# A change to a kernel

A Trainium2 kernel in Tile. Each change is traced through the code before it is run; then its result is given, and at the end why.

## The inputs

From the reference program:

~~~python
D_MODEL = 1024
BATCH = 1
SEQ = 256
DEPTH = 2
N_MIXERS = 2
Q_BLOCK = 128
ROPE_THETA = 10000.0
NORM_EPS = 1e-6
DIFF_HEAD_DIM = 64
DIFF_HEADS = D_MODEL // (2 * DIFF_HEAD_DIM)
DIFF_QK_WIDTH = DIFF_HEADS * 2 * DIFF_HEAD_DIM
DIFF_V_DIM = 2 * DIFF_HEAD_DIM
DIFF_V_WIDTH = DIFF_HEADS * DIFF_V_DIM
MLA_NOPE = 128
MLA_ROPE = 64
MLA_QK_DIM = MLA_NOPE + MLA_ROPE
MLA_V = 128
MLA_HEADS = D_MODEL // MLA_V
MLA_Q_LORA = 3 * D_MODEL // 8
MLA_KV_LORA = D_MODEL // 4
MLA_A_WIDTH = MLA_Q_LORA + MLA_KV_LORA + MLA_ROPE
N_GROUPS = 8
EXPERTS_PER_GROUP = 8
N_EXPERTS = N_GROUPS * EXPERTS_PER_GROUP
TOP_K = 2
EXPERT_FF = D_MODEL // 4
DEPTH_2 = 1
HEAD_DIM = 64
N_HEADS_SWA = D_MODEL // (2 * HEAD_DIM)
N_KV_SWA = max(1, N_HEADS_SWA // 4)
N_HEADS_FOX = D_MODEL // (2 * HEAD_DIM)
WINDOW = 128
BLOCK = 128
D_FF = ((8 * D_MODEL // 3 + 127) // 128) * 128
CONV_WIDTH = 3
EPS = 1e-6
NEG = -1e30
Q_A = N_HEADS_SWA * HEAD_DIM
KV_A = N_KV_SWA * HEAD_DIM
F_B = N_HEADS_FOX
def setup_inputs(seed=0):
    out = dict(first_inputs(seed))
    for name, value in second_inputs(seed + 1).items():
        if name != "x":
            out[name + "_2"] = value
    return out
def setup_inputs(seed=0):
    import zlib
    import numpy as np
    out = dict(_drawn_inputs(seed))
    spreads = {}
    factors = {'diff_lambda_k2': 4.106,
     'mla_q_a_norm': 5.603,
     'mla_kv_a_norm': 2.992,
     'mla_q_norm': 7.694,
     'mla_k_norm': 5.313,
     'moe_b_group': 3.882,
     'moe_b_expert': 3.93,
     'b_ada_2': 3.371,
     'g_attn_2': 7.717,
     'b_f_2': 3.42,
     'sinks_2': 170.309,
     'g_mlp_2': 4.803,
     'conv_b_2': 8.0}
    for name, (base, spread) in spreads.items():
        noise = np.random.default_rng([zlib.crc32(name.encode()), seed]).standard_normal(out[name].shape)
        drawn = base * np.exp(spread * noise) if base else spread * noise
        out[name] = __import__('jax').numpy.asarray(drawn.astype(out[name].dtype))
    for name, factor in factors.items():
        out[name] = (out[name] * factor).astype(out[name].dtype)
    return out
~~~

## The kernel

This version passes the check below. Parts that the changes do not touch are left out, as marked.

~~~python
import math
from contextlib import ExitStack
import concourse.bass as bass
import concourse.tile as tile
from concourse import mybir
from concourse.bass import ds, ts
from concourse._compat import with_exitstack
F32 = mybir.dt.float32
F32R = mybir.dt.float32r
I32 = mybir.dt.int32
AF = mybir.ActivationFunctionType
ALU = mybir.AluOpType
AX = mybir.AxisListType
ET = mybir.EngineType
PSUM = bass.MemoryType.PSUM
P = 128
T = 2
D = 1024
KD = 8
EPS = 1e-6
NEG = -1e30
BIG = 1000.0
CAP = 32
REGIONS = 16
FF2 = 2816
NFF = 22
D_IN = 2312
C_ID, C_MASK, C_ROPE, C_US, C_UI, C_IOTA, C_DIST, C_N = 0, 128, 512, 768, 896, 1024, 1064, 1448
ROWS = (("attn_norm", 16), ("ffn_norm", 16), ("g_attn_2", 8), ("g_mlp_2", 8), ("c_2", 8), ("diff_subln", 1),
        ("mla_q_a_norm", 3), ("mla_kv_a_norm", 2), ("mla_q_nope", 1), ("mla_k_nope", 1))
BCS = (("lq1", 64), ("lk1", 64), ("lq2", 64), ("lk2", 64), ("dq", 64), ("dk", 64), ("mq", 64), ("mk", 64),
       ("rb0", 72), ("rb1", 72), ("bf", 8), ("sinks", 8))
def offsets(table):
    o, n = {}, 0
    for name, k in table:
        o[name] = n
        n += k
    return o, n
VR, NROWS = offsets(ROWS)
BC, NBC = offsets(BCS)
def dram(ap, offset, dims):
    return bass.AP(tensor=ap.tensor, offset=ap.offset + offset, ap=dims)
def view(t, shape):
    v = t[:, :math.prod(shape)]
    if len(shape) == 2:
        v = v.rearrange("p (a b) -> p a b", a=shape[0])
    elif len(shape) == 3:
        v = v.rearrange("p (a b c) -> p a b c", a=shape[0], b=shape[1])
    elif len(shape) == 4:
        v = v.rearrange("p (a b c d) -> p a b c d", a=shape[0], b=shape[1], c=shape[2])
    return v
class Regions:
    def __init__(self, nc, pool, plan):
        self.nc, self.pool, self.plan = nc, pool, plan
        self.free = list(range(REGIONS))
        self.keep = 0
        self.spare, self.turn = [], 0
        self.loaded = 0
        self.tiles = {}
    def _tile(self, i, dt):
        return self.pool.tile([P, 2048], dt, tag=f"R{i}", name=f"R{i}")
    def take(self, shape, dt=F32):
        i = self.free.pop(0)
        self.keep = max(0, self.keep - 1)
        return view(self._tile(i, dt), shape), i
    def give(self, *ids):
        self.free.extend(ids)
        self.fill()
    def pieces(self, n):
        if n:
            self.spare = [self.free.pop(0) for _ in range(n)]
            self.turn = n + 1
            self.keep = max(0, self.keep - n)
        else:
            ids, self.spare = self.spare, []
            self.give(*ids)
    def pair(self):
        n = len(self.spare)
        self.turn = (self.turn + 1) % (n + 2)
        return self._tile(self.spare[self.turn], F32R) if self.turn < n else None
    def want(self, n):
        self.keep = n
        self.fill()
    def fill(self):
        while self.loaded < len(self.plan) and len(self.free) > self.keep:
            key, shape, src = self.plan[self.loaded]
            i = self.free.pop(0)
            v = view(self._tile(i, F32), shape)
            if len(src) == 1:
                self.nc.sync.dma_start(v, src[0])
            else:
                for sub, s in src:
                    self.nc.sync.dma_start(v[sub], s)
            self.tiles[key] = (v, i)
            self.loaded += 1
    def get(self, key):
        return self.tiles[key][0]
    def done(self, *keys):
        for key in keys:
            self.free.append(self.tiles.pop(key)[1])
        self.fill()
def ada_pieces(part):
    if part < 2:
        return [(("ada", part, k), k, 1, 2048 * part, 2048) for k in range(8)]
    return [(("ada", part, k), k, 2, 1024 * part, 1024) for k in range(0, 8, 2)]
def ada_plan(a, add, parts):
    for s in parts:
        for key, k, nk, c0, n in ada_pieces(s):
            add(key, (nk, n), dram(a["w_ada_2"], k * P * 6144 + c0, [[6144, P], [P * 6144, nk], [1, n]]))
            yield
    while True:
        yield
def moe_plan(a, add, i):
    E1 = 1024 * 256
    every = slice(None)
    add(("wr", i), (8, 72),
        ((every, every, slice(0, 8)), dram(a["moe_w_group"], i * D * 8, [[8, P], [1024, 8], [1, 8]])),
        ((every, every, slice(8, 72)), dram(a["moe_w_expert"], i * D * 64, [[64, P], [8192, 8], [1, 64]])))
    def down(g):
        base = (i * 64 + 4 * g) * E1
        for c in range(4):
            h, k = divmod(c, 2)
            add(("moe", i, g, "d", c), (4, 512),
                dram(a["moe_w_down"], base + k * 1024 + h * 512, [[2048, P], [E1, 4], [1, 512]]))
    for g in range(16):
        base = (i * 64 + 4 * g) * E1
        for c in range(4):
            for nm, w in (("g", a["moe_w_gate"]), ("u", a["moe_w_up"])):
                add(("moe", i, g, nm, c), (4, 512), dram(w, base + c * 512, [[2048, P], [E1, 4], [1, 512]]))
            if c == 1 and g:
                down(g - 1)
    down(15)
def make_plan(a, stop):
    plan = []
    def add(key, shape, *src):
        plan.append((key, shape, src))
    def rows(name, w, ncol, k0, nk, c0, nc_):
        add(name, (nk, nc_), dram(w, k0 * P * ncol + c0, [[ncol, P], [P * ncol, nk], [1, nc_]]))
    for hf in range(2):
        for nm, base in (("q", 0), ("k", 1024), ("v", 2048)):
            for kh in range(2):
                rows(("diff", nm, hf, kh), a["diff_w_in"], 3072, 4 * kh, 4, base + 512 * hf, 512)
    ada = ada_plan(a, add, (0,))
    for _ in range(8):
        next(ada)
    for kh in range(4):
        rows(("diff_out", kh), a["diff_w_out"], 1024, 2 * kh, 2, 0, 1024)
    moe_plan(a, add, 0)
    for j, c0, n in ((1, 384, 320), (0, 0, 384)):
        for kh in range(2):
            rows(("mla_a", j, kh), a["mla_w_a"], 704, 4 * kh, 4, c0, n)
    for i in range(2):
        rows(("kvb", i), a["mla_w_kvb"], 2048, 0, 2, 1024 * i, 1024)
        for j in range(2):
            rows(("qb", 2 * i + j), a["mla_w_qb"], 1536, 0, 3, 384 * (2 * i + j), 384)
    for kh in range(4):
        rows(("mla_out", kh), a["mla_w_out"], 1024, 2 * kh, 2, 0, 1024)
    moe_plan(a, add, 1)
    w = a["w_in_2"]
    every = slice(None)
    ada = ada_plan(a, add, (1, 4))
    for kh in range(2):
        add(("mix", "kv", kh), (4, 264),
            ((every, every, slice(0, 256)),
             dram(w, 4 * kh * P * D_IN + 512, [[D_IN, P], [P * D_IN, 4], [1, 256]])),
            ((every, every, slice(256, 264)),
             dram(w, 4 * kh * P * D_IN + 2304, [[D_IN, P], [P * D_IN, 4], [1, 8]])))
    for nm, base in (("qa", 0), ("qb", 768), ("kb", 1280), ("vb", 1792)):
        for kh in range(2):
            rows(("mix", nm, kh), w, D_IN, 4 * kh, 4, base, 512)
            next(ada)
            next(ada)
    for kh in range(4):
        rows(("mix_out", kh), a["w_out_2"], 1024, 2 * kh, 2, 0, 1024)
    ada = ada_plan(a, add, (5,))
    for _ in range(4):
        next(ada)
    for i in range(11):
        rows(("up", 0, i), a["w_up_2"], 2 * FF2, 0, 8, 256 * i, 256)
        rows(("up", 1, i), a["w_up_2"], 2 * FF2, 0, 8, FF2 + 256 * i, 256)
        rows(("down", i), a["w_down_2"], 1024, 2 * i, 2, 0, 1024)
    ends = {1: ("diff_out", 3), 2: ("moe", 0, 15, "d", 3), 3: ("mla_out", 3), 4: ("moe", 1, 15, "d", 3),
            5: ("mix_out", 3)}
    if stop in ends:
        last = [i for i, pl in enumerate(plan) if pl[0] == ends[stop]][0]
        plan = plan[:last + 1]
    return plan
def staged(n, *stages):
    for step in range(n + len(stages) - 1):
        for s in reversed(range(len(stages))):
            if stages[s] is not None and 0 <= step - s < n:
                stages[s](step - s)
@with_exitstack
def tile_model(ctx: ExitStack, tc: tile.TileContext, a: dict, out: bass.AP, stop: int = 6):
    nc = tc.nc
    V, S, G, PE = nc.vector, nc.scalar, nc.gpsimd, nc.tensor
    cp = ctx.enter_context(tc.tile_pool(name="cp", bufs=1))
    sp = ctx.enter_context(tc.tile_pool(name="sp", bufs=1))
    rp = ctx.enter_context(tc.tile_pool(name="rp", bufs=1))
    pp = ctx.enter_context(tc.tile_pool(name="pp", bufs=1, space=PSUM))
    ctx.enter_context(tc.manual_schedule(engines={ET.SP}))
    def sb(shape, tag, bufs=1, dt=F32):
        return sp.tile(shape, dt, tag=tag, name=tag, bufs=bufs)
    def t2(shape):
        return view(sp.tile([P, 512], F32, tag="t2", name="t2", bufs=5), shape)
    def t15():
        return sp.tile([P, 384], F32, tag="t15", name="t15", bufs=8)
    def t1(shape, dt=F32):
        return view(sp.tile([P, 256], dt, tag="t1", name="t1", bufs=9), shape)
    def t4(shape, dt=F32):
        return view(sp.tile([P, 1024], dt, tag="t4", name="t4", bufs=4), shape)
    def phase(*shapes):
        room, o, out = sp.tile([P, 1152], F32, tag="phase", name="phase", bufs=1), 0, []
        for shape in shapes:
            out.append(view(room[:, o:], shape))
            o += math.prod(shape)
        assert o <= 1152
        return out
    def junk(shape):
        return view(sp.tile([P, 512], F32, tag="junk", name="junk", bufs=1), shape)
    def mm_ps():
        return pp.tile([P, 512], F32, tag="mm", name="mm", bufs=3)
    def ad_ps():
        return pp.tile([P, 512], F32, tag="ad", name="ad", bufs=1)
    turn = [0]
    def acc_ps(four):
        turn[0] = (turn[0] + 1) % 4
        return ad_ps() if four and turn[0] == 0 else mm_ps()
    def token_accs():
        return [[mm_ps(), mm_ps()], [mm_ps(), ad_ps()]]
    def sc_ps():
        return pp.tile([P, 512], F32, tag="sc", name="sc", bufs=2)
    def at_ps():
        return pp.tile([P, 512], F32, tag="at", name="at", bufs=2)
    x = cp.tile([P, T, D], F32, tag="x", name="x")
    for t in range(T):
        nc.sync.dma_start(x[:, t, :], dram(a["x"], t * P * D, [[D, P], [1, D]]))
    con = cp.tile([P, C_N], F32, tag="con", name="con")
# ... lines 239 to 241 left out
    bcs = cp.tile([P, NBC], F32, tag="bcs", name="bcs")
    ffng = cp.tile([P, 2, 8], F32, tag="ffng", name="ffng")
    reg = Regions(nc, rp, make_plan(a, stop))
    reg.want(REGIONS - 3)
    nc.sync.dma_start(con[:, C_MASK:C_N], a["c_pack"][:, C_MASK:C_N])
    nc.sync.dma_start(bcs, dram(a["p_bc"], 0, [[0, P], [1, NBC]]))
    nc.sync.dma_start(ffng, a["p_ffn"])
    reg.want(9)
    ident = con[:, C_ID:C_ID + P]
    cmask = con[:, C_MASK:C_MASK + 128]
# ... lines 252 to 257 left out
    def bc(name, n):
        return bcs[:, BC[name]:BC[name] + n]
    one = cp.tile([P, 1], F32, tag="one", name="one")
    V.memset(one, 1.0)
    ones = one.to_broadcast([P, P])
    def exp_log():
        S.preload_act_table_set("natural_log_exp_and_others")
# ... lines 265 to 267 left out
    vT = cp.tile([P, NROWS], F32, tag="vT", name="vT")
    V.tensor_copy(vT, pt[:, :NROWS])
    def vcol(nm, n, off=0):
        return vT[:, VR[nm] + off:VR[nm] + off + n]
    def rsqrt(y, u):
        shp = list(y.shape)
        a1 = sp.tile(shp, F32, tag="rs_a", name="rs_a", bufs=4)
        S.activation(a1, u, AF.Ln)
        S.activation(y, a1, AF.Exp, scale=-0.5)
        a2 = sp.tile(shp, F32, tag="rs_b", name="rs_b", bufs=4)
        V.tensor_tensor(a2, y, y, op=ALU.mult)
        V.scalar_tensor_tensor(a2, a2, -0.5, u, op0=ALU.mult, op1=ALU.mult)
        V.scalar_tensor_tensor(y, a2, 1.5, y, op0=ALU.add, op1=ALU.mult)
    def row_norm():
        ss = sb([P, T], "ms_ss", 2)
        S.activation(t4((D,)), x[:, 0, :], AF.Square, accum_out=ss[:, 0:1])
        V.tensor_tensor_reduce(out=t4((D,)), in0=x[:, 1, :], in1=x[:, 1, :], scale=1.0, scalar=0.0,
                               op0=ALU.mult, op1=ALU.add, accum_out=ss[:, 1:2])
        u = sb([P, T], "ms_u", 2)
        V.tensor_scalar(u, ss, 1.0 / D, EPS, op0=ALU.mult, op1=ALU.add)
        rs = sb([P, T], "rs", 2)
        rsqrt(rs, u)
        return u, rs
    fence = []
    def behind_fence():
        order = ExitStack()
        for ins in fence:
            order.enter_context(tc.issue_after(ins))
        return order
    def row_inverse(t):
        s = sb([P, 2], "ri_s", 2)
        for hf in range(2):
            S.activation(junk((512,)), x[:, t, ts(hf, 512)], AF.Square, accum_out=s[:, hf:hf + 1])
        u = sb([P, 1], "ri_u", 2)
        V.tensor_scalar(u, s[:, 0:1], 1.0 / D, EPS, op0=ALU.mult, op1=ALU.add)
        V.scalar_tensor_tensor(u, s[:, 1:2], 1.0 / D, u, op0=ALU.mult, op1=ALU.add)
        r = sb([P, 1], "ri_r", 2)
        rsqrt(r, u)
        return r
    def split(w):
        shape = tuple(w.shape[1:])
        room = reg.pair()
        if room is None:
            hi, lo = t4(shape, F32R), t4(shape, F32R)
        else:
            hi, lo = view(room[:, 0:1024], shape), view(room[:, 1024:2048], shape)
        with behind_fence():
            S.activation(hi, w, AF.Copy)
            V.tensor_tensor(lo, w, hi.bitcast(F32), op=ALU.subtract)
        return hi, lo
    def split_to(hi, lo, src, scale=None):
        if scale is None:
            first = S.activation(hi, src, AF.Copy)
            V.tensor_tensor(lo, src, hi.bitcast(F32), op=ALU.subtract)
        else:
            first = S.activation(hi, src, AF.Copy, scale=scale)
            V.scalar_tensor_tensor(lo, src, scale, hi.bitcast(F32), op0=ALU.mult, op1=ALU.subtract)
        return first.ins
    def mm3(acc, lt, rt, start, stop, **kw):
        PE.matmul(acc, lhsT=lt[0], rhs=rt[0], start=start, stop=False, **kw)
        PE.matmul(acc, lhsT=lt[0], rhs=rt[1], start=False, stop=False, **kw)
        PE.matmul(acc, lhsT=lt[1], rhs=rt[0], start=False, stop=stop, **kw)
    cs = cp.tile([P, 8], F32, tag="cs", name="cs")
    ca = vcol("c_2", 8)
    S.activation(cs, ca, AF.Exp, scale=-1.0)
    V.tensor_scalar(cs, cs, 1.0, None, op0=ALU.add)
    V.reciprocal(cs, cs)
    V.tensor_tensor(cs, cs, ca, op=ALU.mult)
    modT = cp.tile([P, 6, 8], F32, tag="modT", name="modT")
    garow = cp.tile([P, 512], F32, tag="garow", name="garow")
    class Ada:
        def __init__(self, *parts, room=ad_ps):
            self.todo = [(s, pc) for s in parts for pc in ada_pieces(s)]
            self.room = room
        def step(self, n=1):
            for s, (key, k0, nk, _, ncol) in self.todo[:n]:
                if k0 == 0:
                    self.acc = self.room()
                w, m = reg.get(key), ncol // 4
                with behind_fence():
                    for k in range(nk):
                        for j in range(4):
                            PE.matmul(self.acc[32 * j:32 * j + 32, 0:m],
                                      lhsT=cs[:, k0 + k:k0 + k + 1].to_broadcast([P, 32]),
                                      rhs=w[:, k, m * j:m * j + m], start=(k0 + k == 0), stop=(k0 + k == 7))
                reg.done(key)
                if k0 + nk == 8:
                    self.finish(s, m)
# ... lines 356 to 378 left out
        for hf in range(2):
# ... lines 380 to 388 left out
    def transposed(src, evac):
        for kp in range(4):
            pt = sc_ps() if kp % 2 else at_ps()
            for k2 in range(2):
                for t in range(T):
                    tr = PE.transpose(pt[:, 256 * k2 + 128 * t:256 * k2 + 128 * t + 128], src(t, 2 * kp + k2), ident)
            for k2 in range(2):
                evac(2 * kp + k2, pt[:, ts(k2, 256)])
        return tr.ins
    def gained_hT(src, gain, shift=None):
        hi, r0 = reg.take((KD, 256), F32R)
        lo, r1 = reg.take((KD, 256), F32R)
        def ev(k, ps):
            if shift is None:
                split_to(hi[:, k, :], lo[:, k, :], ps, gain[:, k:k + 1])
            else:
                m = t1((256,))
                V.tensor_scalar(m, ps, gain[:, k:k + 1], shift[:, k:k + 1], op0=ALU.mult, op1=ALU.add)
                split_to(hi[:, k, :], lo[:, k, :], m)
        return (hi, lo), (r0, r1), transposed(src, ev)
# ... lines 409 to 446 left out
    def add_to_x(accs, gate=None):
        for t in range(T):
            for hf in range(2):
                xs = x[:, t, ts(hf, 512)]
                if gate is None:
                    V.tensor_tensor(xs, xs, accs[t][hf], op=ALU.add)
                else:
                    tmp = t2((512,))
                    V.tensor_tensor(tmp, accs[t][hf], gate[hf], op=ALU.mult)
                    V.tensor_tensor(xs, xs, tmp, op=ALU.add)
    def rope_tables(rt, gq, gk):
        for i, nm in enumerate((gq, gk)):
            g = bc(nm, 64)
            for t in range(T):
                G.tensor_tensor(rt[:, i, t, 0, :], ropec[:, t, 0, :], g, op=ALU.mult)
                G.tensor_tensor(rt[:, i, t, 1, 0:32], ropec[:, t, 1, 0:32], g[:, 32:64], op=ALU.mult)
                G.tensor_tensor(rt[:, i, t, 1, 32:64], ropec[:, t, 1, 32:64], g[:, 0:32], op=ALU.mult)
    def rope(dst, src, rt, i, t, n):
        ta = t2((n, 64))
        tb = t2((n, 64))
        V.tensor_tensor(ta, src, rt[:, i, t, 0:1, :].to_broadcast([P, n, 64]), op=ALU.mult)
        for hf in range(2):
            V.tensor_tensor(tb[:, :, 32 * hf:32 * hf + 32], src[:, :, 32 - 32 * hf:64 - 32 * hf],
                            rt[:, i, t, 1:2, 32 * hf:32 * hf + 32].to_broadcast([P, n, 32]), op=ALU.mult)
        G.tensor_tensor(dst, ta, tb, op=ALU.add)
    def softmax_scores(ps, dst, m0, m1, maxes):
        V.tensor_tensor_reduce(out=dst[:, 0:128], in0=ps[:, 0:128], in1=m0, scale=1.0, scalar=-3.0e38,
                               op0=ALU.add, op1=ALU.max, accum_out=maxes[0])
        V.tensor_tensor_reduce(out=dst[:, 128:384], in0=ps[:, 128:384], in1=m1, scale=1.0, scalar=-3.0e38,
                               op0=ALU.add, op1=ALU.max, accum_out=maxes[1])
    QT = ((0, slice(0, 128)), (1, slice(128, 384)))
    def probsT(pc):
        pt = at_ps()
        for b in range(3):
            PE.transpose(pt[:, ts(b, P)], pc[:, ts(b, P)], ident)
        pT = t15()
        S.activation(pT, pt[:, 0:384], AF.Copy)
        return pT
# ... lines 485 to 508 left out
    cT = cp.tile([P, 4, 44], F32, tag="cT", name="cT")
    def conv_columns():
        cw = t1((2, P))[0:88]
        G.dma_start(cw, a["p_conv"])
        pt = at_ps()
        for j in range(2):
            PE.transpose(pt[:, 88 * j:88 * j + 88], cw[:, j, :], ident[0:88, 0:88])
        S.activation(cT, pt[:, 0:176].rearrange("p (a b) -> p a b", a=4), AF.Copy)
    lam_init = 0.8 - 0.6 * math.exp(-0.3 * 0)
    def diff_attention():
# ... lines 519 to 524 left out
        V.tensor_scalar(epsp, u, EPS, None, op0=ALU.mult)
        def factors():
            lt = t1((2, 64))
            ls = sb([P, 2], "ls")
            nlam = sb([P, 1], "nlam")
            V.tensor_tensor(lt[:, 0, :], bc("lq1", 64), bc("lk1", 64), op=ALU.mult)
            V.tensor_tensor(lt[:, 1, :], bc("lq2", 64), bc("lk2", 64), op=ALU.mult)
            V.tensor_reduce(ls, lt, axis=AX.X, op=ALU.add)
            S.activation(ls, ls, AF.Exp)
            V.scalar_tensor_tensor(nlam, ls[:, 1:2], -lam_init, ls[:, 0:1], op0=ALU.add, op1=ALU.subtract)
            sub8 = sb([P, 1], "sub8")
            V.tensor_scalar(sub8, vcol("diff_subln", 1), 1.0 - lam_init, None, op0=ALU.mult)
            return nlam, sub8
        nlam, sub8 = factors()
        vreg, rv = reg.take((2, T, 512))
        held = [rv]
        oT = None
        state = {}
        for hf in range(2):
# ... lines 544 to 546 left out
            for n_, nm in enumerate("qk"):
                dst = qkreg[:, n_].rearrange("p t (g d) -> p t g d", g=8)
                sums = sb([P, T, 8], "sums" + nm, 2)
                def ev(t, ps, n_=n_, dst=dst, sums=sums):
                    pv = ps.rearrange("p (g d) -> p g d", g=8)
                    sq = t2((8, 64))
                    S.activation(sq, pv, AF.Square)
                    V.tensor_reduce(sums[:, t, :], sq, axis=AX.X, op=ALU.add)
                    rope(dst[:, t], pv, rt, n_, t, 8)
# ... lines 556 to 570 left out
            def evv(t, ps, v=v):
                S.activation(v[:, t, :], ps, AF.Copy, scale=rs[:, t:t + 1])
# ... lines 573 to 591 left out
                nm_ = sb([P, T, 2], "nm", 3)
# ... lines 593 to 632 left out
            def stage_c(hh, hf=hf):
                o, ro = state[hh]
                for t in range(T):
                    V.tensor_scalar(o[:, t, :], o[:, t, :], ro[:, t:t + 1], None, op0=ALU.mult)
                pt = at_ps()
                for t in range(T):
                    PE.transpose(pt[:, ts(t, P)], o[:, t, :], ident)
                h = 4 * hf + hh
                split_to(oT[0][:, h, :], oT[1][:, h, :], pt[:, 0:256], sub8)
# ... lines 642 to 648 left out
    def moe(i, held):
        reg.want(1)
        reg.give(*held)
        xT = [t4((4, 256)) for _ in range(2)]
        def ev(k, ps):
            dst = xT[k // 4][:, k % 4, :]
            if k % 2:
                S.activation(dst, ps, AF.Copy)
            else:
                V.tensor_copy(dst, ps)
# ... lines 659 to 664 left out
        for t in range(T):
            for k in range(KD):
                PE.matmul(plv[:, t, :], lhsT=xT[k // 4][:, k % 4, ts(t, P)], rhs=wr[:, k, :],
                          start=(k == 0), stop=(k == KD - 1))
        lg, em, sel, rk, wf = phase((T, 72), (T, 8, 8), (T, 64), (T, 64), (T, 64))
        for t in range(T):
            V.scalar_tensor_tensor(lg[:, t, :], plv[:, t, :], rs[:, t:t + 1], bc(f"rb{i}", 72),
# ... lines 672 to 680 left out
        def b8(z):
            return z.to_broadcast([P, T, 8])
        def first_max(src, tag):
            mx = sb([P, T, 1], tag + "mx")
            V.tensor_reduce(mx, src, axis=AX.X, op=ALU.max)
            eq = sb([P, T, 8], tag + "eq")
            V.tensor_tensor(eq, src, b8(mx), op=ALU.is_equal)
            V.scalar_tensor_tensor(eq, eq, -100.0, io8b, op0=ALU.mult, op1=ALU.add)
            mi = sb([P, T, 1], tag + "mi")
            V.tensor_reduce(mi, eq, axis=AX.X, op=ALU.min)
            oh = sb([P, T, 8], tag + "oh")
            V.tensor_tensor(oh, eq, b8(mi), op=ALU.is_equal)
            return mx, oh
# ... lines 694 to 701 left out
        V.scalar_tensor_tensor(e2, o1, NEG, e1, op0=ALU.mult, op1=ALU.add)
        m2, o2 = first_max(e2, "b")
        o12 = sb([P, T, 8], "o12")
        V.tensor_tensor(o12, o1, o2, op=ALU.add)
# ... lines 706 to 714 left out
        PE.matmul(pc[:, 0:64], lhsT=ones, rhs=sel[:, 1, :], start=False, stop=True)
        V.scalar_tensor_tensor(rk, sel, -BIG, pk[:, 0:128].rearrange("p (t e) -> p t e", t=2),
                               op0=ALU.mult, op1=ALU.add)
        def combine():
            ge = sb([P, T, 8], "ge")
            V.tensor_tensor(ge, gl, b8(gmx), op=ALU.subtract)
            S.activation(ge, ge, AF.Exp)
            gs = sb([P, T, 1], "gs")
            V.tensor_reduce(gs, ge, axis=AX.X, op=ALU.add)
            ed = sb([P, T, 1], "ed")
            V.tensor_tensor(ed, m2, m1, op=ALU.subtract)
            S.activation(ed, ed, AF.Exp)
            w1 = sb([P, T, 1], "w1")
            V.scalar_tensor_tensor(w1, ed, 1.0, gs, op0=ALU.add, op1=ALU.mult)
            V.reciprocal(w1, w1)
            w2 = sb([P, T, 1], "w2")
            V.tensor_tensor(w2, ed, w1, op=ALU.mult)
            ow = sb([P, T, 8], "ow")
            V.tensor_tensor(ow, o1, b8(w1), op=ALU.mult)
            ow2 = sb([P, T, 8], "ow2")
            V.tensor_tensor(ow2, o2, b8(w2), op=ALU.mult)
            V.tensor_tensor(ow, ow, ow2, op=ALU.add)
            for t in range(T):
                V.tensor_tensor(wf[:, t].rearrange("p (g e) -> p g e", g=8),
                                goh[:, t, :, None].to_broadcast([P, 8, 8]),
                                ow[:, t, None, :].to_broadcast([P, 8, 8]), op=ALU.mult)
            cmx = sb([1, 16], "cmx")
            V.tensor_reduce(cmx, pc[0:1, 0:64].rearrange("p (g e) -> p g e", g=16), axis=AX.X, op=ALU.max)
            cnt = sb([1, 16], "cnt", 1, I32)
            V.tensor_copy(cnt, cmx)
            return cnt
        sl4 = iota[:, 0:32][:, None, :].to_broadcast([P, 4, 32])
        reg.done(("wr", i))
        ovx = [t2((4, P)) for _ in range(2)]
        ovy = [sp.tile([P, 512], F32R, tag="t2", name="t2", bufs=5) for _ in range(2)]
# ... lines 750 to 752 left out
        ov4 = [t15() for _ in range(4)]
        r2 = sb([P, T, 4], "r2")
        def one_hot(rks, ov=False):
            gm = view(ov4[0], (T, 4, 32)) if ov else t1((T, 4, 32))
            for t in range(T):
                V.tensor_tensor(gm[:, t], sl4, rks[:, t, :, None].to_broadcast([P, 4, 32]), op=ALU.is_equal)
            return gm
        def gather_half(gm, xg, hb):
            pg = sc_ps()
            for k4 in range(4):
                for t in range(T):
                    PE.matmul(pg[:, ts(k4, P)], lhsT=h[:, t, 4 * hb + k4, :], rhs=gm[:, t].rearrange("p a b -> p (a b)"),
                              start=(t == 0), stop=(t == 1))
            V.tensor_tensor(xg[hb], pg.rearrange("p (k n) -> p k n", k=4),
                            gain[:, 4 * hb:4 * hb + 4, None].to_broadcast([P, 4, P]), op=ALU.mult)
        def slots():
            xg = t4((KD, P))
            return [xg[:, 0:4, :], xg[:, 4:8, :]]
        def gather(rks, ov=False):
            gm = one_hot(rks, ov)
            xg = ovx if ov else slots()
            for hb in range(2):
                gather_half(gm, xg, hb)
            return gm, xg
        def scatter_matrix(g, gm, ov=False):
            gw = view(ov4[1], (T, 4, 32)) if ov else t1((T, 4, 32))
            for t in range(T):
                V.tensor_tensor(gw[:, t], gm[:, t], wf[:, t, 4 * g:4 * g + 4, None].to_broadcast([P, 4, 32]),
                                op=ALU.mult)
            ptr = at_ps()
            for t in range(T):
                PE.transpose(ptr[:, ts(t, P)], gm[:, t].rearrange("p a b -> p (a b)"), ident)
            for t in range(T):
                PE.matmul(ptr[:, 256:257], lhsT=gw[:, t].rearrange("p a b -> p (a b)"), rhs=one,
                          start=(t == 0), stop=(t == 1))
            sc = ovs if ov else t1((256,), F32R)
            S.activation(sc, ptr[:, 0:256], AF.Copy)
            ws = ovw1 if ov else sb([P, 1], "ws", 2)
            V.tensor_copy(ws, ptr[:, 256:257])
            return sc, ws
        def gate_up_chunk(g, pgu, xg, c):
            for nm, co in (("g", 0), ("u", 256)):
                w = reg.get(("moe", i, g, nm, c))
                for kk in range(2):
                    for j in range(4):
                        gate_up_mm(pgu, xg, 2 * c + kk, j, co, w[:, j, ts(kk, 256)])
        def gate_up(g, xg, ov=False):
            pgu = ad_ps()
            for c in range(4):
                gate_up_chunk(g, pgu, xg, c)
            return hidden_T(hidden(pgu, ov), ov)
        def gate_up_mm(pgu, xg, k, j, co, w):
            PE.matmul(pgu[32 * j:32 * j + 32, co:co + 256], lhsT=xg[k // 4][:, k % 4, 32 * j:32 * j + 32], rhs=w,
                      start=(k == 0 and co == 0), stop=(k == 7), skip_group_check=True)
        def hidden(pgu, ov=False):
            hid = ov4[3][:, 0:256] if ov else t1((256,))
            S.activation(hid, pgu[:, 0:256], AF.Silu)
            hd = ov4[0][:, 0:256] if ov else t1((256,))
            V.tensor_tensor(hd, hid, pgu[:, 256:512], op=ALU.mult)
            return hd
        def hidden_T(hd, ov=False):
            pt = at_ps()
            for k in range(2):
                PE.transpose(pt[:, ts(k, P)], hd.rearrange("p (q k) -> p k q", k=2)[:, k, :], ident)
            hT2 = view(ov4[1], (2, P)) if ov else t1((2, P))
            V.tensor_copy(hT2, pt[:, 0:256].rearrange("p (k n) -> p k n", k=2))
            return hT2
        def down_mm(g, hT2):
            pys = []
            for hf in range(2):
                py = mm_ps()
                for k in range(2):
                    w = reg.get(("moe", i, g, "d", 2 * hf + k))
                    for j in range(4):
                        PE.matmul(py[32 * j:32 * j + 32, :], lhsT=hT2[:, k, 32 * j:32 * j + 32], rhs=w[:, j, :],
                                  start=(k == 0), stop=(k == 1))
                pys.append(py)
            return pys
        def weighted(pys, hf, ws, ov=False, tables=False):
            if ov:
                y = ovy
            else:
                room = t4((2, 512), F32R)
                y = [room[:, 0, :], room[:, 1, :]]
            ins = split_to(y[0], y[1], pys[hf], ws)
            if tables:
                with tc.issue_after(ins):
                    exp_log()
            return y
        def scatter(hf, sc, y):
            pos = [mm_ps() for _ in range(T)]
            for part in range(2):
                for t in range(T):
                    PE.matmul(pos[t], lhsT=sc[:, ts(t, P)], rhs=y[part], start=(part == 0), stop=(part == 1))
            for t in range(T):
                xs = x[:, t, ts(hf, 512)]
                V.tensor_tensor(xs, xs, pos[t], op=ALU.add)
        def down_more(g, hT2, sc):
            pys = down_mm(g, hT2)
            for hf in range(2):
                scatter(hf, sc[0], weighted(pys, hf, sc[1], True))
        def more_rounds(g):
            V.tensor_scalar(r2, r2, float(CAP), None, op0=ALU.subtract)
            gm, xg = gather(r2, True)
            sc = scatter_matrix(g, gm, True)
            pgu = ad_ps()
            for c in range(4):
                for w, co in ((a["moe_w_gate"], 0), (a["moe_w_up"], 256)):
                    for j in range(4):
                        G.dma_start(ovw, dram(w, (i * 64 + 4 * g + j) * 1024 * 256 + c * 512, [[2048, P], [1, 512]]))
                        for kk in range(2):
                            gate_up_mm(pgu, xg, 2 * c + kk, j, co, ovw[:, ts(kk, 256)])
            down_more(g, hidden_T(hidden(pgu, True), True), sc)
        def rounds(g, n, first):
            with tc.If(n > first * CAP):
                with tc.For_i(0, (n - first * CAP + CAP - 1) // CAP, 1):
                    more_rounds(g)
        gm, xg = one_hot(rk[:, :, 0:4]), slots()
        pgu = ad_ps()
        for c in range(4):
            if c % 2 == 0:
                gather_half(gm, xg, c // 2)
            gate_up_chunk(0, pgu, xg, c)
            reg.done(*[("moe", i, 0, nm, c) for nm in "gu"])
        cnt = combine()
        last = None
        for g in range(17):
            if g == 15:
                reg.want(8)
            if g < 16:
                n = nc.values_load(cnt[0:1, g:g + 1], min_val=0, max_val=256)
            if 0 < g < 16:
                pgu = ad_ps()
                for c in range(2):
                    gate_up_chunk(g, pgu, xg, c)
            if last is not None:
                n_, hT2, sc = last[:3]
            if 0 < g < 16:
                pys = down_mm(g - 1, hT2)
                ys = [weighted(pys, hf, sc[1]) for hf in range(2)]
            if 0 < g < 16:
                for c in range(2, 4):
                    gate_up_chunk(g, pgu, xg, c)
            if g < 16:
                hd = hidden(pgu)
            if last is not None:
                if g < 16:
                    for hf in range(2):
                        scatter(hf, sc[0], ys[hf])
                with tc.If(n_ > CAP):
                    if g > 1:
                        down_more(g - 1, *last[3])
                        rounds(g - 1, n_, 2)
                    else:
                        V.tensor_copy(r2, rk[:, :, 0:4])
                        rounds(g - 1, n_, 1)
                if g == 16:
                    pys = down_mm(15, hT2)
                    for hf in range(2):
                        scatter(hf, sc[0], weighted(pys, hf, sc[1], tables=hf == 0))
                    reg.want((7, 9)[i])
                reg.done(*[("moe", i, g - 1, "d", c) for c in range(4)])
            more = None
            if 0 < g < 16:
                with tc.If(n > CAP):
                    V.tensor_scalar(r2, rk[:, :, 4 * g:4 * g + 4], float(CAP), None, op0=ALU.subtract)
                    gm_o, xg_o = gather(r2, True)
                    sc_o = scatter_matrix(g, gm_o, True)
                    more = (gate_up(g, xg_o, True), sc_o)
                reg.done(*[("moe", i, g, nm, c) for c in range(4) for nm in "gu"])
            if g < 16:
                sc = scatter_matrix(g, gm)
                if g < 15:
                    gm, xg = one_hot(rk[:, :, 4 * g + 4:4 * g + 8]), slots()
                    gather_half(gm, xg, 0)
                hT2 = hidden_T(hd)
                if g < 15:
                    gather_half(gm, xg, 1)
                last = (n, hT2, sc, more)
        reg.give(rh)
    def mla():
        reg.pieces(2)
        hT, hr, _ = gained_hT(lambda t, k: x[:, t, ts(k, P)], vcol("attn_norm", 8, 8))
        aa, raa = reg.take((T, 704))
        aT0, ra0 = reg.take((KD, 256), F32R)
        aT1, ra1 = reg.take((KD, 256), F32R)
        aT = (aT0, aT1)
        sa = sb([P, T, 3], "sa")
        ga = vcol("mla_q_a_norm", 5)
        def columns(j, c0, n, width):
            def ev(t, ps):
                S.activation(junk((n,)), ps[:, 0:n], AF.Square, accum_out=sa[:, t, j:j + 1])
                V.tensor_copy(aa[:, t, c0:c0 + width], ps)
            gemm_tok(hT, [(("mla_a", j, kh), 4) for kh in range(2)], width, ev)
        def normed(j, c0, n):
            ua = sb([P, T], "ua", 2)
            V.scalar_tensor_tensor(ua, sa[:, :, j], 1.0 / n, epsp, op0=ALU.mult, op1=ALU.add)
            ra = sb([P, T], "ra", 2)
            rsqrt(ra, ua)
            S.activation(aa[:, 0, c0:c0 + n], aa[:, 0, c0:c0 + n], AF.Copy, scale=ra[:, 0:1])
            V.tensor_scalar(aa[:, 1, c0:c0 + n], aa[:, 1, c0:c0 + n], ra[:, 1:2], None, op0=ALU.mult)
            for k in range(c0 // P, (c0 + n) // P):
                pt = at_ps()
                for t in range(T):
                    PE.transpose(pt[:, ts(t, P)], aa[:, t, ts(k, P)], ident)
                split_to(aT0[:, k, :], aT1[:, k, :], pt[:, 0:256], ga[:, k:k + 1])
        columns(1, 384, 256, 320)
        u, rs = row_norm()
        epsp = sb([P, T], "epsp")
        V.tensor_scalar(epsp, u, EPS, None, op0=ALU.mult)
        rt, kpe, pq = phase((2, T, 2, 64), (T, 64), (512,))
        rope_tables(rt, "mq", "mk")
        normed(1, 384, 256)
        columns(0, 0, 384, 384)
        reg.want(6)
        reg.give(*hr)
        normed(0, 0, 384)
        for t in range(T):
# ... lines 971 to 977 left out
        held = []
        oT = None
        state = {}
        for i in range(2):
# ... lines 982 to 991 left out
            for c in range(2):
                ws = split(w[:, :, ts(c, 512)])
                for t in range(T):
# ... lines 995 to 1002 left out
                    S.activation(vv[:, t, hh:hh + 2, :], pv[:, :, 1, :], AF.Copy)
            reg.done(("kvb", i))
            uk = sb([P, T, 4], "uk", 2)
            V.tensor_tensor(uk, ks, sa[:, :, 2:3].to_broadcast([P, T, 4]), op=ALU.add)
# ... lines 1007 to 1014 left out
            for j2 in range(2):
# ... lines 1016 to 1023 left out
                for t in range(T):
# ... lines 1025 to 1029 left out
                    rope(qp[:, t, 2 * j2:2 * j2 + 2, :], pv[:, :, 128:192], rt, 0, t, 2)
                reg.done(("qb", 2 * i + j2))
            uq = sb([P, T, 4], "uq", 2)
            V.tensor_scalar(uq, qss, 1.0 / 192, EPS, op0=ALU.mult, op1=ALU.add)
# ... lines 1034 to 1045 left out
            def stage_a(h, qp=qp, kp=kp, qn=qn, kn=kn, qs=qs, nqs=nqs):
# ... lines 1047 to 1060 left out
                V.tensor_scalar(kT, pt[:, 256:512], gqk[:, 0:1], None, op0=ALU.mult)
                ps = sc_ps()
                rsl = slice(64 * (h % 2), 64 * (h % 2) + 64)
                PE.matmul(ps[:, 0:128], lhsT=qT[:, 0:128], rhs=kT[:, 0:128], start=True, stop=False)
# ... lines 1065 to 1068 left out
            def stage_b(h, vv=vv, i=i):
                pT = probsT(state[h])
                po = at_ps()
                PE.matmul(po[:, 0:256], lhsT=vv[:, 0, h, :], rhs=pT[:, 0:256], start=True, stop=False,
                          skip_group_check=True)
                PE.matmul(po[:, 128:256], lhsT=vv[:, 1, h, :], rhs=pT[:, 256:384], start=False, stop=True,
                          skip_group_check=True)
                split_to(oT[0][:, 4 * i + h, :], oT[1][:, 4 * i + h, :], po[:, 0:256])
# ... lines 1077 to 1096 left out
    def mixer():
# ... lines 1098 to 1105 left out
        def evkv(t, ps):
            for r in range(2):
                V.tensor_copy(kd[:, t, :, :].rearrange("p (v r) d -> p v r d", r=2)[:, :, r, :],
                              ps[:, 0:128].rearrange("p (v d) -> p v d", v=2))
            S.activation(va[:, t].rearrange("p a b -> p (a b)"), ps[:, 128:256], AF.Copy)
            V.tensor_tensor(fl[:, t, :], ps[:, 256:264], bc("bf", 8), op=ALU.add)
        gemm_tok(hT, [(("mix", "kv", kh), 4) for kh in range(2)], 264, evkv)
        def ev_to(dst):
            def f(t, ps):
                (S.activation(dst[:, t, :], ps, AF.Copy) if t else V.tensor_copy(dst[:, t, :], ps))
            return f
# ... lines 1117 to 1122 left out
        V.tensor_scalar(ab, ab, 1.0, None, op0=ALU.add)
        S.activation(ab, ab, AF.Ln)
        V.scalar_tensor_tensor(fl, fl, 0.0, ab, op0=ALU.min, op1=ALU.subtract)
        pf = at_ps()
        PE.matmul(pf[:, 0:8], lhsT=uincl, rhs=fl[:, 0, :], start=True, stop=True)
# ... lines 1128 to 1139 left out
        def pair_T(src):
            pt = at_ps()
            for t in range(T):
                PE.transpose(pt[:, ts(t, P)], src(t), ident)
            dst = t1((256,))
            V.tensor_copy(dst, pt[:, 0:256])
            return dst
        def av(po, c, v0, v1, pT):
            rs_ = slice(64 * c, 64 * c + 64)
            PE.matmul(po[rs_, 0:256], lhsT=v0, rhs=pT[:, 0:256], start=True, stop=False, skip_group_check=True)
            PE.matmul(po[rs_, 128:256], lhsT=v1, rhs=pT[:, 256:384], start=False, stop=True, skip_group_check=True)
        def swa_a(h):
# ... lines 1152 to 1158 left out
            rsl = slice(64 * c, 64 * c + 64)
            ps = sc_ps()
            PE.matmul(ps[:, 0:128], lhsT=qT[rsl, 0:128], rhs=kT[rsl, 0:128], start=True, stop=True)
            PE.matmul(ps[:, 128:384], lhsT=qT[rsl, 128:256], rhs=kT[rsl, 0:256], start=True, stop=True)
# ... lines 1163 to 1166 left out
        def swa_b(h):
            hp, c = divmod(h, 2)
            if c == 0:
                state["po"] = at_ps()
            pT = probsT(state[h])
            av(state["po"], c, va[:, 0, hp // 2, :], va[:, 1, hp // 2, :], pT)
            if c == 1:
                split_to(oT[0][:, hp, :], oT[1][:, hp, :], state["po"][:, 0:256])
# ... lines 1175 to 1188 left out
        def fox_b(h):
            hp, c = divmod(h, 2)
            if c == 0:
                state["po"] = at_ps()
            pT = probsT(state[h])
            av(state["po"], c, vb[:, 0, ts(h, 64)], vb[:, 1, ts(h, 64)], pT)
            if c == 1:
                split_to(oT[0][:, 4 + hp, :], oT[1][:, 4 + hp, :], state["po"][:, 0:256])
        staged(8, swa_a, None, swa_b)
        for nm, dst in (("qb", qb), ("kb", kb), ("vb", vb)):
# ... lines 1199 to 1205 left out
    def mlp(held):
# ... lines 1207 to 1213 left out
        def up(j):
# ... lines 1215 to 1238 left out
            state[j] = hs
        def down(j):
            i, j2 = divmod(j, 2)
            if j == NFF - 2:
                state["gate"] = gate_row(5)
            hs = state.pop(j)
            ws = split(reg.get(("down", i))[:, j2, :])
            for t in range(T):
                for hf in range(2):
                    mm3(accs[t][hf], [z[:, ts(t, P)] for z in hs], [z[:, ts(hf, 512)] for z in ws],
                        j == 0, j == NFF - 1)
            if j2 == 1:
                reg.done(("up", 0, i), ("up", 1, i), ("down", i))
# ... lines 1252 to 1269 left out
    held = diff_attention()
# ... lines 1271 to 1273 left out
        held = mla()
# ... lines 1275 to 1277 left out
        held = mixer()
# ... lines 1279 to 1283 left out
_WEIGHTS = ['x', 'diff_w_in', 'diff_w_out', 'mla_w_a', 'mla_w_qb', 'mla_w_kvb', 'mla_w_out', 'moe_w_group',
# ... lines 1285 to 1327 left out
def kernel(**inputs):
# ... lines 1329 to 1335 left out
    for name, a in _arrays(inputs).items():
        arrays[f"in_{name}_dram"] = a
        args[name] = nc.dram_tensor(f"in_{name}_dram", a.shape, _mybir.dt.from_np(a.dtype),
                                    kind="ExternalInput").ap()
    out = nc.dram_tensor("out_0_dram", (1, 256, 1024), _mybir.dt.float32, kind="ExternalOutput").ap()
# ... lines 1341 to 1345 left out
~~~

## The check

Each version is built for the chip and then run in the instruction-level simulator with its race detector on. The run must end, and the outputs must be finite and agree with the reference within bounds. A version can fail by a data race, a semaphore race, a deadlock, NaN or inf, wrong values, a read of memory that it has not written, or a refusal by the build. The simulator fills memory that was never written with NaN and refuses most reads of bytes that still belong to an earlier tile. Tile gives a tile its slot at its first write; tiles of one tag take their slots in the order in which the code first writes them, while other ready work may be reordered; a deadlock over slots is found when the kernel is built.

## Change 1, to the kernel above

~~~diff
--- before.py
+++ after.py
@@ -867,6 +867,18 @@
             with tc.If(n > first * CAP):
                 with tc.For_i(0, (n - first * CAP + CAP - 1) // CAP, 1):
                     more_rounds(g)
+        def further(g):
+            V.tensor_scalar(r2, rk[:, :, 4 * g:4 * g + 4], float(CAP), None, op0=ALU.subtract)
+            gm_o, xg_o = gather(r2, True)
+            return xg_o, scatter_matrix(g, gm_o, True)
+        def beyond(g, n, more):
+            with tc.If(n > CAP):
+                if g:
+                    down_more(g, *more)
+                    rounds(g, n, 2)
+                else:
+                    V.tensor_copy(r2, rk[:, :, 0:4])
+                    rounds(0, n, 1)
         gm, xg = one_hot(rk[:, :, 0:4]), slots()
         pgu = ad_ps()
         for c in range(4):
@@ -876,59 +888,71 @@
             reg.done(*[("moe", i, 0, nm, c) for nm in "gu"])
         cnt = combine()
         last = None
-        for g in range(17):
-            if g == 15:
-                reg.want(8)
-            if g < 16:
-                n = nc.values_load(cnt[0:1, g:g + 1], min_val=0, max_val=256)
-            if 0 < g < 16:
+        for g in range(15):
+            n = nc.values_load(cnt[0:1, g:g + 1], min_val=0, max_val=256)
+            if g:
                 pgu = ad_ps()
                 for c in range(2):
                     gate_up_chunk(g, pgu, xg, c)
-            if last is not None:
-                n_, hT2, sc = last[:3]
-            if 0 < g < 16:
+                n_, hT2, sc, more = last
                 pys = down_mm(g - 1, hT2)
                 ys = [weighted(pys, hf, sc[1]) for hf in range(2)]
-            if 0 < g < 16:
                 for c in range(2, 4):
                     gate_up_chunk(g, pgu, xg, c)
-            if g < 16:
-                hd = hidden(pgu)
-            if last is not None:
-                if g < 16:
-                    for hf in range(2):
-                        scatter(hf, sc[0], ys[hf])
-                with tc.If(n_ > CAP):
-                    if g > 1:
-                        down_more(g - 1, *last[3])
-                        rounds(g - 1, n_, 2)
-                    else:
-                        V.tensor_copy(r2, rk[:, :, 0:4])
-                        rounds(g - 1, n_, 1)
-                if g == 16:
-                    pys = down_mm(15, hT2)
-                    for hf in range(2):
-                        scatter(hf, sc[0], weighted(pys, hf, sc[1], tables=hf == 0))
-                    reg.want((7, 9)[i])
+            hd = hidden(pgu)
+            if g:
+                for hf in range(2):
+                    scatter(hf, sc[0], ys[hf])
+                beyond(g - 1, n_, more)
                 reg.done(*[("moe", i, g - 1, "d", c) for c in range(4)])
             more = None
-            if 0 < g < 16:
+            if g:
                 with tc.If(n > CAP):
-                    V.tensor_scalar(r2, rk[:, :, 4 * g:4 * g + 4], float(CAP), None, op0=ALU.subtract)
-                    gm_o, xg_o = gather(r2, True)
-                    sc_o = scatter_matrix(g, gm_o, True)
-                    more = (gate_up(g, xg_o, True), sc_o)
+                    xg_o, sc_o = further(g)
+                    pgu = ad_ps()
+                    for c in range(4):
+                        gate_up_chunk(g, pgu, xg_o, c)
+                    more = (hidden_T(hidden(pgu, True), True), sc_o)
                 reg.done(*[("moe", i, g, nm, c) for c in range(4) for nm in "gu"])
-            if g < 16:
-                sc = scatter_matrix(g, gm)
-                if g < 15:
-                    gm, xg = one_hot(rk[:, :, 4 * g + 4:4 * g + 8]), slots()
-                    gather_half(gm, xg, 0)
-                hT2 = hidden_T(hd)
-                if g < 15:
-                    gather_half(gm, xg, 1)
-                last = (n, hT2, sc, more)
+            sc = scatter_matrix(g, gm)
+            gm, xg = one_hot(rk[:, :, 4 * g + 4:4 * g + 8]), slots()
+            gather_half(gm, xg, 0)
+            hT2 = hidden_T(hd)
+            gather_half(gm, xg, 1)
+            last = (n, hT2, sc, more)
+        reg.want(8)
+        with tc.manual_schedule(engines={ET.PE}):
+            n = nc.values_load(cnt[0:1, 15:16], min_val=0, max_val=256)
+            pgu = sc_ps()
+            for c in range(2):
+                gate_up_chunk(15, pgu, xg, c)
+            n_, hT2, sc, more = last
+            pys = down_mm(14, hT2)
+            for hf in range(2):
+                scatter(hf, sc[0], weighted(pys, hf, sc[1]))
+            beyond(14, n_, more)
+            reg.done(*[("moe", i, 14, "d", c) for c in range(4)])
+            pgu_o = ad_ps()
+            with tc.If(n > CAP):
+                xg_o, sc_o = further(15)
+                for c in range(2):
+                    gate_up_chunk(15, pgu_o, xg_o, c)
+            for c in range(2, 4):
+                gate_up_chunk(15, pgu, xg, c)
+            hd = hidden(pgu)
+            sc = scatter_matrix(15, gm)
+            hT2 = hidden_T(hd)
+            with tc.If(n > CAP):
+                for c in range(2, 4):
+                    gate_up_chunk(15, pgu_o, xg_o, c)
+                more = (hidden_T(hidden(pgu_o, True), True), sc_o)
+            reg.done(*[("moe", i, 15, nm, c) for c in range(4) for nm in "gu"])
+            beyond(15, n, more)
+            pys = down_mm(15, hT2)
+            for hf in range(2):
+                scatter(hf, sc[0], weighted(pys, hf, sc[1], tables=hf == 0))
+        reg.want((7, 9)[i])
+        reg.done(*[("moe", i, 15, "d", c) for c in range(4)])
         reg.give(rh)
     def mla():
         reg.pieces(2)
~~~

### Trace

1. Hunks in order.
   - Hunk 1 adds `further(g)` (`r2`, `ovx`, `ov4[0]`, `ov4[1]`, `ovs`, `ovw1`, two "sc" PSUM tiles, one "at") and `beyond(g, n, more)` (`If` around `down_more`/`rounds`).
   - Hunk 2a cuts the loop from 17 trips to `range(15)`, drops the guards and inlines `gate_up` for the overflow.
   - Hunk 2b puts group 15 in `tc.manual_schedule(engines={ET.PE})`. Its accumulator is `pgu = sc_ps()`, and the overflow one is `pgu_o = ad_ps()`, filled in two separate `If` blocks.
   - Hunk 2c moves `reg.want(8)`, `reg.done` of group 15, and the last down and scatter out of the loop.

2. Loop trips 0, 1, 7 and 14.
   - Trip 0: `if g:` is false, so `hd = hidden(pgu)` reads the accumulator built before the loop. `more = None`, and `last` holds (n, hT2, sc, None).
   - Trip 1: `n_, hT2, sc, more = last` unpacks it, and `beyond(0, n_, None)` takes `else`. That is `V.tensor_copy(r2, rk[:, :, 0:4])` and `rounds(0, n, 1)`, the old `g > 1` false branch.
   - Trip 7: `beyond(6, ...)` runs `down_more(6, *more)` with the (hT2, sc) pair of trip 6, and only then does `further(7)` overwrite `ovs`, `ovw1` and `ov4[1]`.
   - Trip 14: `rk[:, :, 60:64]` is the one-hot source for group 15. Both halves of `xg` are written.
   - Does rebinding `more = None` lose the pair? `beyond` has consumed it already. It closes there.

3. Inlined `gate_up`: `pgu = ad_ps()` sits inside the `If`, while the ordinary `pgu` had its last reader in `hidden(pgu)` before `beyond`. "ad" has one buffer. `more_rounds` in `beyond(g-1)` also takes it and finishes with `hidden(pgu, True)`. First writes in code order are ordinary, more_rounds, overflow, each after the previous one's last read. No cycle.

4. Group 15's accumulator moves to "sc", which has two buffers. Chunks 0 and 1 are written first, chunks 2 and 3 only after `beyond(14)` and the first overflow block. Can the "sc" tiles taken in between get a slot?
   - `beyond(14)` reaches `more_rounds`, then `gather`, then two `gather_half` calls, each with `pg = sc_ps()`. `further(15)` does the same.
   - One slot is held by `pgu`. The other serves hb=0: eight matmuls, then `V.tensor_tensor(xg[hb], pg...)` frees it, and hb=1 takes it again.
   - This requires that a free slot is handed out and not a strict alternation. The allocator works from a free pool. The code itself also holds at least four of the five "t2" buffers (`ovx`, `ovy`) for the whole layer. One free slot is enough.
   - With PE in code order, the hb=1 matmuls wait for a Vector read that depends only on earlier matmuls. No cycle.

5. Written bits of that bank. `start=(k == 0 and co == 0)` with output partitions 32j:32j+32 clears the 2 KiB bank on quadrant j. The Trainium skill's PSUM page gives the zero region as bank × written quadrants.
   - Chunk 0 issues co=0 with k=0 for j=0..3, then k=1 for each j, then co=256, whose k=0 meets clear bits and overwrites.
   - Chunks 2 and 3 (k=4..7) have no start and add. Do the matmuls between clear anything? They go to the other "sc" slot and to the "mm", "at" and "ad" banks. Live tiles do not share a bank.
   - `pgu_o` has the same pattern in "ad": k=0..3 in the first `If`, k=4..7 in the second. Between them PE writes `pgu` (sc), `ptr` and `pt` (at). The sum survives.

6. The two `If(n > CAP)` blocks. Could the second run without the first? Both test the same `n`, loaded once at the top of the block, so both run or neither does. `pgu_o`, `xg_o` and `sc_o` are then either all written or never read. A tile carried from one `If` to a later one also occurs in the retained loop: `ovs` and `ov4[1]` are written in trip g and read in trip g+1.

7. Overflow scratch between those blocks.
   - `xg_o` is `ovx`; `scatter_matrix(15, gm)` and `hidden_T(hd)` run with ov=False and use t1 tiles, so `ovx`, `ovs` and `ovw1` stay intact.
   - `hidden(pgu_o, True)` writes `ov4[3]` and `ov4[0]`; the overflow `gm` in `ov4[0]` was last read in `further`. `hidden_T(..., True)` writes `ov4[1]` after `gw` was read by its matmul.
   - `r2` set by `further(15)` is untouched until `rounds(15, n, 2)`, where `more_rounds` subtracts CAP first. The rank offset is therefore 64 on the first extra round, as before.

8. "mm" slots with PE fixed. `pys = down_mm(14, hT2)` takes 2 of 3. `scatter(0)` needs two: the third, and that of `pys[0]`, free after `split_to(..., pys[0], ws)`. PE waits for S and V there, and neither waits for a later PE instruction. For hf=1, the V adds of hf=0 and the split of `pys[1]` free the slots. `down_more` and the final down use the same sequence. No cycle.

9. SBUF slots.
   - t4 (4 buffers): `xg` for group 15 holds one until chunk 3, now across `scatter` and two `If` blocks. `weighted` takes one per half, so at most 3 are live.
   - t1 (9 buffers): at the block's start `gm`, `sc` and `hT2` are visible; `hT2` ends with `down_mm(14, hT2)` and `sc` with `scatter(1)` of group 14. Later `gm`, two for `hidden`, `gw`, `sc` and `hT2` give six. The old loop carried as many, since it also had the next `gm`. Whether `ovs` or its neighbours use t1 is in left-out lines, and either way the peak does not grow.

10. Regions. Before the block, one region is h, 4 are d14, 8 are gu15 and 3 are d15, leaving 0 free (keep 0).
    - `reg.want(8)` loads nothing. `done` of d14 makes 4 free, still not above 8. `done` of gu15 makes 12 free, so four loads follow, the first being d15 c=3.
    - Does `reg.get(("moe", i, 15, "d", c))` in `beyond(15)` find its key? `reg.done` of gu15 stands before `beyond(15, n, more)`, so all four keys exist.
    - Those loads enter d14's regions. All readers of d14 (`down_mm(14)` and `down_more(14)`) were emitted before. The SP order stays acyclic. gu15 is given up only after the second overflow block has read chunks 2 and 3.

11. Last part. `beyond(15)` precedes `down_mm(15)`, as in the old trip 16, so adds into `x` keep that order. `tables=hf == 0` still stands after the last Silu. `reg.want((7, 9)[i])` still precedes `done` of d15.

12. The nested `manual_schedule`. The outer one names SP, the inner one PE. Does fixing PE remove any wait? It fixes order on the engine, and dependencies by tile access are still tracked. The traced PE order is executable by steps 4, 5, 8 and 10. If SP fell back to automatic order inside, its loads would still follow tile dependencies. How the builder nests the two contexts is not shown, and no fault is inferred from that.

13. Operands: both new accumulators are [P, 512] F32 PSUM tiles of one bank. They are written by PE, read by S (`Silu`) and V (one PSUM input, with `hid` in SBUF). All are legal.

14. Weighing. The riskiest new access is `pgu` held half summed in an "sc" bank across the loop of `rounds(14, ...)`. It closes on `sc` having two buffers and `gather_half` evacuating each `pg` at once. The next is `pgu_o` across two conditionals, closed by the shared `n`. No fault was found; the residue is builder behaviour around nested manual order with `If`. The forecast is a pass.

Verdict before the run: it passes the check (chance of passing: 84 in 100).

### Result

The version deadlocked.

~~~text
DeadlockException: Deadlock detected!
Tile phase_10246 (needed by I-10247, InstTensorTensor from kernel.py::461) is waiting for a slot of tag 'phase' (without tag= or offset=, a tile's tag is its name) of pool 'sp' (bufs=1); all of that tag's slots are held by phase_1581.
Tile sc_9478 (needed by I-9403, BassTileConditionalBlock from kernel.py::875) is waiting for a slot of tag 'sc' (without tag= or offset=, a tile's tag is its name) of pool 'pp' (bufs=2); only 1 of that tag's slots is held (by sc_9330), but this control-flow block can't start until as many are free as its body uses.
If the tiles on a line above must be live at the same time, raise bufs= for their tag or give some of them another tag.
  line 1365, in kernel: with _tile.TileContext(nc) as tc:
~~~

## Trying a fix

The "sc" line names the block at `kernel.py::875`, which is `with tc.If(n > CAP):` in `beyond`. Its body needs `sc_9478`, while `sc_9330`, evidently `pgu = sc_ps()` of group 15, holds one of two buffers. That `pgu` is read by `hidden` only after `beyond(14, n_, more)` and the first overflow block. Both bodies call `gather`, whose two `gather_half` calls each take an "sc" tile. The block asks for both slots before it starts, so step 4's reuse of one free slot cannot help. `phase_10246` is the later wait; `phase_1581` stays held behind the blocked layer. The change to `sc_ps()` set this off. A repair that keeps `pgu` in "sc" across these blocks must leave one "sc" slot unused by these bodies. "ad" is needed inside them, so `gather` gets one tile for both halves.

~~~diff
--- before.py
+++ after.py
@@ -758,6 +758,7 @@
                 V.tensor_tensor(gm[:, t], sl4, rks[:, t, :, None].to_broadcast([P, 4, 32]), op=ALU.is_equal)
             return gm
-        def gather_half(gm, xg, hb):
-            pg = sc_ps()
+        def gather_half(gm, xg, hb, pg=None):
+            if pg is None:
+                pg = sc_ps()
             for k4 in range(4):
                 for t in range(T):
@@ -772,6 +773,7 @@
             gm = one_hot(rks, ov)
             xg = ovx if ov else slots()
+            pg = sc_ps()
             for hb in range(2):
-                gather_half(gm, xg, hb)
+                gather_half(gm, xg, hb, pg)
             return gm, xg
         def scatter_matrix(g, gm, ov=False):
~~~

Each overflow body now uses one "sc" tile, so `pgu` may keep the other. The second half's matmuls wait for the Vector read of the first half, and each column group begins with `start`, so values stay the same. No printed tag other than "sc" is held by group 15 and also fully needed by these bodies. The remaining risk is `pgu_o`, first written in one conditional and finished in another, and the nested manual order, which this deadlock may have hidden. Chance of passing: 77 in 100.

The patched version passed the check.

The run confirms that with one `pg` per `gather` the blocks can start while `pgu` keeps its "sc" slot; the patched version was not run on a chip. It cures the fault and keeps the change whole, but gives up the overlap of one overflow half's matmuls with the Vector read of the other, in the retained loop too. "Each overflow body now uses one "sc" tile" is false of group 15's second `with tc.If(n > CAP):`, which takes none.

## Why change 1 failed

The rule is the message's own: this control-flow block can't start until as many of the "sc" slots are free as its body uses. Reuse inside the body does not lower that to one while the body takes two tiles.

The passing kernel kept its accumulator in "ad" and ran `hd = hidden(pgu)` before any of these blocks, so no "sc" tile had to live across a block. In the change the fixed PE order puts chunks 2 and 3 of `pgu` behind the blocks, and `hidden(pgu)` needs those chunks. The slot could therefore not come free before the block that waited for it.

On a chip. The build stops while the instructions are being ordered, so no program exists and nothing reaches a chip.

The trace in hindsight. Step 4 went wrong. It asked the right question, whether `pg = sc_ps()` inside `beyond(14)` and `further(15)` could find a slot beside the held `pgu`, and closed it with "One free slot is enough". That treats the block's body as straight code in which hb=0 frees the slot for hb=1.

Its comparison with "t2" proves nothing: `ovx` and `ovy` leave at most one buffer, but no printed line inside these blocks takes a new "t2" tile.

The printed code gave a warning. Two `sc_ps()` calls per `gather` match `bufs=2` exactly, and the old loop had no "sc" tile whose reader stood behind an `If`.

Step 12 called the PE order executable partly on the strength of step 4, so that conclusion falls with it. Step 14 repeated the false closure by resting `pgu` on "`sc` having two buffers". Step 8 also judged `down_more` as straight code. Its "mm" result is not contradicted, but it did not ask what the block needs free at its start. The two carried accumulators, which steps 5 and 6 accept, also stand in the patched version, which passed.

To carry over. When a change keeps a tile live across a control-flow block, such as a `tc.If`, whose body does not use that tile, count the new tiles of its tag that the whole body takes, nested loops included, and require that many free slots before the block starts.
